# A change to a kernel

A Trainium2 kernel in Tile. Each change is traced through the code before it is run; then its result is given, and at the end why.

## The inputs

From the reference program:

~~~python
D_MODEL = 2048
BATCH = 1
SEQ = 256
DEPTH = 1
ATTN_WIDTH = D_MODEL // 2
HEAD_DIM_ATTN = 128
N_HEADS_ATTN = ATTN_WIDTH // HEAD_DIM_ATTN
DILATION_PATTERNS = ((128, 1), (512, 4), (2048, 16))
RET_WIDTH = D_MODEL // 2
N_HEADS_RET = 4
RET_V_DIM = RET_WIDTH // N_HEADS_RET
RET_QK_DIM = RET_V_DIM // 2
RET_CHUNK = 128
MIX_WIDTH = ATTN_WIDTH + RET_WIDTH
IN_SPLIT_SIZES = (ATTN_WIDTH, ATTN_WIDTH, ATTN_WIDTH, ATTN_WIDTH,
                  N_HEADS_RET * RET_QK_DIM, N_HEADS_RET * RET_QK_DIM, RET_WIDTH, RET_WIDTH)
IN_PROJ_WIDTH = sum(IN_SPLIT_SIZES)
IN_SPLIT_IDX = tuple(int(i) for i in np.cumsum(IN_SPLIT_SIZES)[:-1])
NORM_EPS = 1e-6
MASK_VALUE = -1e30
DEPTH_2 = 2
N_A = DEPTH_2 // 2
N_B = DEPTH_2 - N_A
A_QK_DIM = 128
A_V_DIM = 2 * A_QK_DIM
A_HEADS = D_MODEL // A_V_DIM
A_WIDTH = A_HEADS * A_V_DIM
B_HEAD_DIM = 128
B_HEADS = D_MODEL // B_HEAD_DIM
B_WIDTH = B_HEADS * B_HEAD_DIM
BLOCK = 128
NEG = -1e30
EPS = 1e-5
_drawn_inputs = setup_inputs
def setup_inputs(seed=0):
    out = dict(first_inputs(seed))
    for name, value in second_inputs(seed + 1).items():
        if name != "x":
            out[name + "_2"] = value
    return out
def setup_inputs(seed=0):
    import zlib
    import numpy as np
    out = dict(_drawn_inputs(seed))
    spreads = {}
    factors = {'norm_gain': 8.0,
     'b_ada': 3.62,
     'final_gain': 2.694,
     'b_mod_2': 5.839,
     'a_lam_k2_2': 8.0,
     'a_subln_g_2': 8.0,
     'kv_b_mod_2': 8.0}
    for name, (base, spread) in spreads.items():
        noise = np.random.default_rng([zlib.crc32(name.encode()), seed]).standard_normal(out[name].shape)
        drawn = base * np.exp(spread * noise) if base else spread * noise
        out[name] = __import__('jax').numpy.asarray(drawn.astype(out[name].dtype))
    for name, factor in factors.items():
        out[name] = (out[name] * factor).astype(out[name].dtype)
    return out
~~~

## The kernel

This version passes the check below. Parts that the changes do not touch are left out, as marked.

~~~python
import math
from contextlib import ExitStack
import concourse.bass as bass
import concourse.tile as tile
from concourse import mybir
from concourse.masks import make_identity
from concourse._compat import with_exitstack
F32 = mybir.dt.float32
F32R = mybir.dt.float32r
I32 = mybir.dt.int32
AF = mybir.ActivationFunctionType
ALU = mybir.AluOpType
AX = mybir.AxisListType
P = 128
S = 256
D = 2048
KT = 16
CW = 1024
NEG = -1e30
HUGE = 1e34
QS = 128.0 ** -0.5
ALPHA = 4.0 ** 0.25
LAM_INIT = 0.8 - 0.6 * math.exp(0.0)
RAW_BUFS = 7
# ... lines 25 to 48 stand in the diff
    nc = tc.nc
    PSUM = bass.MemoryType.PSUM
    cst = ctx.enter_context(tc.tile_pool(name="cst", bufs=1))
    stp = ctx.enter_context(tc.tile_pool(name="stp", bufs=SPLIT_BUFS))
    hyp = ctx.enter_context(tc.tile_pool(name="hyp", bufs=HY_BUFS))
    blkp = ctx.enter_context(tc.tile_pool(name="blkp", bufs=15))
    tmp = ctx.enter_context(tc.tile_pool(name="tmp", bufs=2))
    drp = ctx.enter_context(tc.tile_pool(name="drp", bufs=1, space=bass.MemoryType.DRAM))
    pacc = ctx.enter_context(tc.tile_pool(name="pacc", bufs=4, space=PSUM))
    psd = ctx.enter_context(tc.tile_pool(name="psd", bufs=4, space=PSUM))
    pfree = {"ps": 4, "s": 4, "pT": 2, "bias": 2, "hy": HY_BUFS, "blk": 15}
    users = {}
    cnt = [0]
    def uid(s):
        cnt[0] += 1
        return f"{s}{cnt[0]}"
    def ptile():
        return psd.tile([P, 512], F32, tag="ps", name=uid("ps"))
    def blk():
        assert pfree["blk"] > 0
        pfree["blk"] -= 1
        return blkp.tile([P, CW], F32, tag="blk", name=uid("blk"))
    def need_blk(n_):
        return ("wait", lambda: pfree["blk"] >= n_)
    def done(name, n_, total):
        users[name] = users.get(name, 0) + 1
        if users[name] == total:
            pfree["blk"] += n_
    def t_(shape, tag, bufs=2, dt=F32):
        return tmp.tile(shape, dt, tag=tag, name=uid(tag), bufs=bufs)
    def c_(shape, name, dt=F32):
        return cst.tile(shape, dt, tag=name, name=name)
    V, AC, PE, GP = nc.vector, nc.scalar, nc.tensor, nc.gpsimd
    def mm(o, l, r, start, stop):
        PE.matmul(o, l, r, start=start, stop=stop, skip_group_check=True)
    def rsqrt(y, v, n):
        t = t_([P, n], "rsq")
        yi = y.bitcast(I32)
        V.tensor_scalar(yi, v.bitcast(I32), 1, None, op0=ALU.logical_shift_right)
        V.tensor_scalar(yi, yi, -1, 0x5F3759DF, op0=ALU.mult, op1=ALU.add)
        for _ in range(3):
            V.scalar_tensor_tensor(t, y, -0.5, y, op0=ALU.mult, op1=ALU.mult)
            V.tensor_tensor(t, t, v, op=ALU.mult)
            V.scalar_tensor_tensor(y, t, 1.5, y, op0=ALU.add, op1=ALU.mult)
    class Sched:
        def __init__(self):
            self.act, self.queue, self.width, self.freed = [], [], WIDTH, 0
        def add(self, gen, front=False):
            if front:
                self.act.insert(0, [gen, None])
            else:
                self.queue.append(gen)
# ... lines 101 to 135 left out
                return ptile() if arg == "ps" else True
# ... lines 137 to 148 left out
        def until(self, cond):
            n = 0
            while not cond():
                self.tick()
                n += 1
                assert n < 400, "stuck"
    sched = Sched()
    ready = set()
    def when(*keys):
        return ("wait", lambda: all(k in ready for k in keys))
    ident = c_([P, P], "ident")
    make_identity(nc, ident)
    ones = c_([P, P], "ones")
# ... lines 162 to 165 left out
    vc, v1, v2, v3 = c_([P, 32], "vc"), c_([P, 80], "v1"), c_([P, P], "v2"), c_([P, P], "v3")
    cth, cact = c_([P, 32], "cth"), c_([P, 32], "cact")
# ... lines 168 to 179 left out
        AC.activation(cth, vc, AF.Tanh, scale=0.5)
        V.scalar_tensor_tensor(cact, cth, 1.0, vc, op0=ALU.add, op1=ALU.mult)
        V.tensor_scalar(cact, cact, 0.5, None, op0=ALU.mult)
# ... lines 183 to 199 left out
        for i, nm in enumerate(("a_lam_q1_2", "a_lam_k1_2", "a_lam_q2_2", "a_lam_k2_2")):
# ... lines 201 to 207 left out
        return stp.tile([P, CW], F32, tag="raw", name=uid("raw"), bufs=RAW_BUFS)
    xT = c_([P, KT, S], "xT")
    ss = c_([P, 4], "ss")
    rst = c_([P, 512], "rst")
# ... lines 212 to 218 left out
        AC.activation(t, t, AF.Square, accum_out=ss[:, 2 * ti + hf : 2 * ti + hf + 1])
# ... lines 220 to 227 left out
    def broadcast_cols(cols, dst):
        nn = len(cols)
        dg = t_([P, 512], "s", 4)
        for i, c in enumerate(cols):
            V.tensor_scalar(dg[:, i * P : (i + 1) * P], ident, c, None, op0=ALU.mult)
        pb = ptile()
        mm(pb[:, 0 : nn * P], ones, dg[:, 0 : nn * P], True, True)
        AC.copy(dst[:, 0 : nn * P], pb[:, 0 : nn * P])
# ... lines 236 to 238 left out
        for _ in range(4):
# ... lines 240 to 261 left out
        for _ in range(4):
# ... lines 263 to 305 left out
        p_, n_ = shape
# ... lines 307 to 311 left out
        V.tensor_scalar(u, e, 2.0, None, op0=ALU.add)
        V.reciprocal(u, u)
        V.tensor_tensor(u, u, e, op=ALU.mult)
        V.tensor_tensor(e, u, u, op=ALU.mult)
# ... lines 316 to 319 left out
        V.tensor_tensor(w, w, u, op=ALU.mult)
        V.tensor_scalar(u, x, 0.0, None, op0=ALU.min)
# ... lines 322 to 324 left out
    subc = c_([P, 2], "subc")
# ... lines 326 to 338 left out
        V.tensor_scalar(afg, fgain, ALPHA, None, op0=ALU.mult)
# ... lines 340 to 351 left out
        V.tensor_scalar(lam, lam, LAM_INIT, None, op0=ALU.add)
    A1, B1 = c_([P, KT], "A1"), c_([P, KT], "B1")
    A2, B2 = c_([P, KT], "A2"), c_([P, KT], "B2")
    A3, B3 = c_([P, KT], "A3"), c_([P, KT], "B3")
    A4, B4 = c_([P, KT], "A4"), c_([P, KT], "B4")
    g1c, g2c = c_([P, KT], "g1c"), c_([P, KT], "g2c")
# ... lines 358 to 382 left out
        for kt in range(4 * i, 4 * i + 4):
# ... lines 384 to 403 left out
    def mod_ss(w, ccol, A, B, bshift, bscale, gain, beta, key, i):
        v = w.rearrange("(k p) (g n) -> k p g n", p=P, n=D)
        def src(kt):
            return v[kt, :, 0:2, i * 512 : (i + 1) * 512]
        return Slice(src, ccol, lambda sl: shift_scale(sl, i, A, B, bshift, bscale, gain, beta, (key, i)))
    def mod_gate(w, ccol, i, done, row=None):
# ... lines 410 to 414 left out
    ss1 = [mod_ss(w_ada, 0, A1, B1, lambda: bada[:, 0:16], lambda: bada[:, 16:32], lambda: ngain, None, "h1", i)
           for i in range(4)]
    ss2 = [mod_ss(wm0, 16, A2, B2, lambda: v2[:, 0:16], lambda: v2[:, 16:32], lambda: fgain, None, "h2", i)
           for i in range(4)]
    ss3 = [mod_ss(wkv, 16, A3, B3, lambda: v2[:, 96:112], lambda: v2[:, 112:128], lambda: v3[:, 0:16],
                  lambda: v3[:, 16:32], "h3", i) for i in range(4)]
    ss4 = [mod_ss(wm1, 16, A4, B4, lambda: v2[:, 48:64], lambda: v2[:, 64:80], lambda: v3[:, 0:16],
                  lambda: v3[:, 16:32], "h4", i) for i in range(4)]
    gt1 = [mod_gate(w_ada, 0, i, lambda sl, i=i: gate_cols(sl, i, g1c, lambda: bada[:, 32:48], "g1")) for i in range(2)]
    gt2 = [mod_gate(wm0, 16, i, lambda sl, i=i: gate_cols(sl, i, g2c, lambda: v2[:, 32:48], "g2")) for i in range(2)]
    gt3 = [mod_gate(wm1, 16, i, lambda sl, i=i: gate_rows(sl, i),
                    a["b_mod_2"][1:2, 2 * D + i * CW : 2 * D + (i + 1) * CW]) for i in range(2)]
    H = {}
    def hy_tile():
# ... lines 429 to 460 stand in the diff
        def more():
            rest()
            AC.activation(x, x, AF.Identity, bias=ab0[:, kt : kt + 1], scale=ag0[:, kt : kt + 1])
            ready.add(("xa", kt))
        return more
    makers = {"h1": make_h1, "h2": make_h2, "h3": make_h3, "h4": make_h4}
    def need_h(key, kt):
        if (key, kt) not in H:
            if key[0] == "h":
                sched.until(lambda: (key, kt) in ready)
                makers[key](kt)()
            else:
                sched.until(lambda: (key, kt) in H)
# ... lines 474 to 502 stand in the diff
            o = r.banks[0][:, 0:S]
            mm(o, hi[:, w], h[:, 0, :], ck.first and j == 0, False)
            mm(o, hi[:, w], h[:, 1, :], False, False)
            mm(o, lo[:, w], h[:, 0, :], False, ck.last and j == 7)
# ... lines 507 to 559 stand in the diff
            AC.activation(s[:, cs], s[:, cs], AF.Exp, bias=mx[:, i : i + 1], accum_out=sm[:, i : i + 1])
    def biased(s, pscore, bias, groups, mx):
        for cs, i in groups:
            V.tensor_tensor_reduce(s[:, cs], pscore[:, cs], bias[:, cs], 1.0, -3.0e38, ALU.add, ALU.max,
                                   mx[:, i : i + 1])
    FULL = [(slice(0, 256), 0), (slice(256, 512), 1)]
    CAUS = [(slice(0, 256), 0), (slice(256, 384), 1)]
    def gate_feat(kt_key, o, z):
        y = t_([P, S], "w1", W1)
        V.scalar_tensor_tensor(y, o, 0.5, z, op0=ALU.mult, op1=ALU.mult)
        hy = hy_tile()
        AC.copy(hy[:, 0, :], y)
        V.tensor_tensor(hy[:, 1, :], y, hy[:, 0, :].bitcast(F32), op=ALU.subtract)
        H[kt_key] = hy
    def dilated_head(h):
        yield when("dl", "ka", "qa")
        cs = slice((h % 4) * S, (h % 4 + 1) * S)
        q, k = T["qa"][h // 4][:, cs], T["ka"][h // 4][:, cs]
        sc = yield ("get", "ps")
        for ti in range(2):
# ... lines 580 to 622 left out
    def dilated_gate(h):
        yield when("za", ("dil", h))
        yield ("wait", lambda: pfree["hy"] > 0)
        cs = slice((h % 4) * S, (h % 4 + 1) * S)
# ... lines 627 to 632 left out
        for ti, o in ((0, o0), (1, o1)):
# ... lines 634 to 638 left out
        V.tensor_scalar(dst, dst, 0.5, None, op0=ALU.mult)
# ... lines 640 to 643 left out
        cs = slice(h * S, (h + 1) * S)
        q, k = T["qkr"][0][:, cs], T["qkr"][1][:, cs]
        sc = yield ("get", "ps")
# ... lines 647 to 656 left out
        V.tensor_tensor(w, w, s, op=ALU.add)
        yield
        V.scalar_tensor_tensor(s, sc, QS, w, op0=ALU.mult, op1=ALU.mult)
# ... lines 660 to 664 left out
        for ti in range(2):
# ... lines 666 to 674 left out
    def tok_gate(o, rs, z, keys, col):
        yield ("get", "s")
        y = t_([P, 512], "s", 4)
        for ti in range(2):
# ... lines 679 to 689 left out
        yield ("wait", lambda: pfree["hy"] > 1)
        for b in range(2):
            hy = hy_tile()
            src = tr[:, b * S : (b + 1) * S]
# ... lines 694 to 701 left out
        yield ("free", "ps")
    def ret_gate(h):
        yield when("zr", ("ret", h))
        cs = slice(h * S, (h + 1) * S)
        yield from tok_gate([T["qkr"][0][:, cs], T["qkr"][1][:, cs]], rs_ret[:, 2 * h : 2 * h + 2],
                            [T["zr"][0][:, cs], T["zr"][1][:, cs]], [("y1", 8 + 2 * h), ("y1", 9 + 2 * h)], None)
# ... lines 708 to 835 stand in the diff
    def causal_transpose(tr, s):
        for i, c in enumerate((256, 0, 128)):
            PE.transpose(tr[:, i * P : (i + 1) * P], s[:, c : c + P], ident)
    def diff_head(h):
        r_ = h // 4
        yield when(f"dq{r_}", f"dk{r_}", "cz", "cols")
        hh = h % 4
# ... lines 843 to 858 left out
        for m in range(2):
            for cs, i in CAUS:
                AC.activation(s[m][:, cs], s[m][:, cs], AF.Exp, bias=mx[:, 2 * m + i : 2 * m + i + 1],
                              scale=slope, accum_out=sm[:, 2 * m + i : 2 * m + i + 1])
        V.reciprocal(sm, sm)
        V.tensor_scalar(sm[:, 2:4], sm[:, 2:4], lam, None, op0=ALU.mult)
        for cs, i in CAUS:
# ... lines 866 to 883 left out
        cs = slice(hh * S, (hh + 1) * S)
        mm(ov[:, 0:S], pT[:, 0:P], v[0][:, cs], True, True)
        mm(ov[:, S : 2 * S], pT[:, P : 2 * P], v[0][:, cs], True, False)
        mm(ov[:, S : 2 * S], pT[:, 2 * P : 3 * P], v[1][:, cs], False, True)
        done(f"dv{r_}", 2, 4)
        yield ("free", "pT")
        yield
        rows_rms(ov, rs_dif[:, 2 * h : 2 * h + 2], 1e-5, S, qs_[:, base : base + S], qs_[:, base + S : base + 2 * S])
        yield ("free", "ps")
# ... lines 893 to 914 stand in the diff
    def evac_zf(r):
        sched.until(lambda: pfree["blk"] >= 1)
        ft["t"] = blk()
# ... lines 918 to 927 stand in the diff
        logsig(lf, zfs, [16, S])
        V.tensor_tensor_scan(F, ones[0:16, 0:1].to_broadcast([16, S]), lf, 0.0, op0=ALU.mult, op1=ALU.add)
        V.tensor_scalar(lf, F, -1.0, None, op0=ALU.mult)
        nc.sync.dma_start(fdr, lf)
        yield
        pt = yield ("get", "ps")
        for ti in range(2):
            PE.transpose(pt[:, ti * 16 : (ti + 1) * 16], F[:, ti * P : (ti + 1) * P], ident[0:16, 0:16])
        yield
        V.tensor_copy(Fc.rearrange("p t h -> p (t h)"), pt[:, 0:32])
        yield ("free", "ps")
# ... lines 939 to 946 stand in the diff
        yield ("get", "bias")
        nf = t_([P, S], "w1", W1)
        nc.sync.dma_start(nf, fdr[h, :].partition_broadcast(P))
        bias = t_([P, 384], "bias")
        yield
        AC.activation(bias[:, 0:256], nf, AF.Identity, bias=Fc[:, 1, h : h + 1])
        AC.activation(bias[:, 256:384], nf[:, 0:P], AF.Identity, bias=Fc[:, 0, h : h + 1])
        hh = h % 8
        cs = slice((hh % 4) * S, (hh % 4 + 1) * S)
        q, k = T[f"fq{r_}"][hh // 4][:, cs], T[f"fk{r_}"][hh // 4][:, cs]
        sc = yield ("get", "ps")
# ... lines 958 to 987 left out
        mm(ov[:, P:S], v[1][:, c], pT[:, S : S + P], False, True)
        done(f"fv{r_}", 2, 8)
        yield ("free", "pT")
        yield
        AC.copy(q, ov[:, 0:S])
        yield ("free", "ps")
# ... lines 994 to 1005 stand in the diff
        yield ("wait", lambda: all(("xa", kt) in ready for kt in range(KT)) and "late" in ready)
        for i in range(2):
            for ti in range(2):
                yield need_blk(1)
                xk[ti, i] = blk()
# ... lines 1011 to 1026 left out
    def evac_out(rng_i):
        def f(r):
            sched.until(lambda: ("g3", rng_i) in ready and ("xk", rng_i) in ready)
            for b in range(4):
                ti, hf = b // 2, b % 2
                cs = slice(hf * 512, (hf + 1) * 512)
                t = t_([P, 512], "th")
                x = xk[ti, rng_i][:, cs]
                V.tensor_tensor(t, r.banks[b], gbc[rng_i][:, cs], op=ALU.mult)
                V.tensor_tensor(x, x, t, op=ALU.add)
                V.bn_stats(bst[:, ti, rng_i * 2 + hf, :], x)
                if rng_i == 1 and hf == 1:
                    finish(ti)
# ... lines 1040 to 1055 left out
    gpos["o3"] = len(gi)
    for i in range(2):
        add_range(a["b_w_out_2"][0], i * CW, list(range(KT)), "tok", "y3", evac_out(i))
    gpos["end"] = len(gi)
    plan = []
    def spread(slices, g0, g1):
# ... lines 1062 to 1076 stand in the diff
    n_ = 0
    for kt in range(KT):
        stream.append(("M", ss1[0], kt))
        if kt == 1:
            stream.append(("D", load_1))
            stream.append(("F", use_1))
# ... lines 1083 to 1089 left out
    for g, ck in enumerate(gi):
# ... lines 1091 to 1094 left out
        if g == 4:
            stream.append(("D", load_2))
            stream.append(("F", lambda: sched.add(columns(), front=True)))
    assert p_ == len(plan)
    dma_at = [0]
    use_at = [0]
    prepped = [-1]
# ... lines 1102 to 1108 stand in the diff
            if it[0] in "DF":
                if it[0] == "D":
                    it[1]()
                dma_at[0] += 1
                continue
            if held[0] == RAW_BUFS:
                break
            t = raw()
            held[0] += 1
            if it[0] == "X":
                nc.sync.dma_start(t, xw[:, it[1], it[2] * CW : (it[2] + 1) * CW])
# ... lines 1120 to 1162 stand in the diff
            it[1]()
            return
        t = raws.pop(i)
        if it[0] == "X":
# ... lines 1167 to 1188 stand in the diff
            lo = stp.tile([P, CW], F32R, tag="lo", name=uid("lo"))
            if ck.kind == "zf":
                src = t[:, 0:128].rearrange("p (k n) -> p k n", k=8)
                hv = hi.rearrange("p (k n) -> p k n", k=8)[:, :, 0:16]
                lv = lo.rearrange("p (k n) -> p k n", k=8)[:, :, 0:16]
# ... lines 1194 to 1197 left out
            else:
                AC.copy(hi, t)
                rest = begin_h(g - LEAD) if g >= LEAD else []
# ... lines 1201 to 1224 left out
    for h in range(8):
        sched.add(diff_gate(h))
    sched.add(forget())
    for h in range(16):
        sched.add(fox_head(h))
    for h in range(16):
# ... lines 1231 to 1237 stand in the diff
        drop.setdefault(g, []).append(key)
# ... lines 1239 to 1248 stand in the diff
        if g == gpos["o3"] - 16:
# ... lines 1250 to 1258 stand in the diff
            r.evac(r)
        sched.tick()
_INS = ["x", "c", "norm_gain", "w_ada", "b_ada", "w_in", "w_out", "ret_decay_logit_f", "ret_decay_logit_b",
        "final_gain", "c_2", "w_mod_2", "b_mod_2", "ln_g_2", "ln_b_2", "a_w_in_2", "a_w_out_2", "a_lam_q1_2",
        "a_lam_k1_2", "a_lam_q2_2", "a_lam_k2_2", "a_subln_g_2", "kv_w_mod_2", "kv_b_mod_2", "kv_w_2", "kv_b_f_2",
# ... lines 1264 to 1280 left out
~~~

## The check

Each version is built for the chip and then run in the instruction-level simulator with its race detector on. The run must end, and the outputs must be finite and agree with the reference within bounds. A version can fail by a data race, a semaphore race, a deadlock, NaN or inf, wrong values, a read of memory that it has not written, or a refusal by the build. The simulator fills memory that was never written with NaN and refuses most reads of bytes that still belong to an earlier tile. Tile gives a tile its slot at its first write; tiles of one tag take their slots in the order in which the code first writes them, while other ready work may be reordered; a deadlock over slots is found when the kernel is built.

## Change 1, to the kernel above

~~~diff
--- before.py
+++ after.py
@@ -25,24 +25,28 @@
 SPLIT_BUFS = 3
 HY_BUFS = 18
 LEAD = 2
-PE_SLICES = lambda ss1, gt1, ss2, gt2, ss3, ss4: []
 WIDTH = 4
 W1 = 5
 HLEAD = 2
-PE_LAG = -1
-PHASES2, NPH2 = ((0, 8), (8, 16)), 4
-PHASES = ((0, 4), (4, 8), (8, 16))
+SEGS1 = ((range(7), 0, 4), (range(7), 4, 8), (range(7), 8, 16))
+SEGS2 = ((range(4), 0, 8), (range(4), 8, 16), (range(4, 8), 0, 16))
+SEGS3 = ((range(4), 0, 16),)
+SEGS4 = ((range(4), 0, 16),)
+PLAN = (("ss1", 1, 4, "p", 0, "p", 52), ("gt1", 0, 2, "p", 56, "o1", 10), ("ss2", 0, 2, "o1", -4, "a", -5),
+        ("ss2", 2, 4, "a", 0, "a", 28), ("gt2", 0, 2, "a", 32, "a", 60), ("ss3", 0, 4, "a", 60, "b", -16),
+        ("ss4", 0, 1, "b", -16, "b", -4), ("ss4", 1, 4, "b", 4, "b2", -4), ("gt3", 0, 1, "b2", 8, "o3", -4),
+        ("gt3", 1, 2, "o3", 0, "o3", 20))
 class Slice:
     def __init__(self, src, ccol, done, row=None):
         self.src, self.ccol, self.done, self.row = src, ccol, done, row
         self.acc = None
-        self.pe = False
 class Chunk:
-    def __init__(self, src, kt, rng, first, last, kind):
-        self.src, self.kt, self.rng, self.first, self.last, self.kind = src, kt, rng, first, last, kind
+    def __init__(self, src, kts, rng, first, last, kind):
+        self.src, self.kts, self.rng, self.first, self.last, self.kind = src, kts, rng, first, last, kind
+        self.width = CW // len(kts)
 class Range:
-    def __init__(self, kind, evac, act):
-        self.kind, self.evac, self.act = kind, evac, act
+    def __init__(self, kind, evac, act, nb):
+        self.kind, self.evac, self.act, self.nb = kind, evac, act, nb
         self.banks = None
 @with_exitstack
 def two_block_kernel(ctx: ExitStack, tc: tile.TileContext, a: dict, out: bass.AP):
@@ -429,32 +433,39 @@
         assert pfree["hy"] > 0
         pfree["hy"] -= 1
         return hyp.tile([P, 2, S], F32R, tag="hy", name=uid("hy"))
-    def affine_split(key, t, A, B, kt):
+    def affine_split(key, t, A, B, kt, fast=False):
         h = hy_tile()
         hf = t_([P, S], "w1", W1)
         H[key, kt] = h
+        sc, bi = A[:, kt : kt + 1], B[:, kt : kt + 1]
         def rest():
-            AC.activation(hf, t, AF.Identity, bias=B[:, kt : kt + 1], scale=A[:, kt : kt + 1])
-            AC.copy(h[:, 0, :], hf)
+            if fast:
+                AC.activation(h[:, 0, :], t, AF.Identity, bias=bi, scale=sc)
+            AC.activation(hf, t, AF.Identity, bias=bi, scale=sc)
+            if not fast:
+                AC.copy(h[:, 0, :], hf)
             V.tensor_tensor(h[:, 1, :], hf, h[:, 0, :].bitcast(F32), op=ALU.subtract)
         return rest
     def make_h1(kt):
         t = t_([P, S], "w1", W1)
         V.tensor_tensor(t, xT[:, kt, :], rst[:, 0:S], op=ALU.mult)
         return affine_split("h1", t, A1, B1, kt)
-    def make_h2(kt):
+    def make_h2(kt, rs=None):
         t = t_([P, S], "w1", W1)
-        V.tensor_tensor(t, xT[:, kt, :], rst[:, 0:S], op=ALU.mult)
-        rest = affine_split("h2", t, A2, B2, kt)
+        V.tensor_tensor(t, xT[:, kt, :], rst[:, 0:S] if rs is None else rs, op=ALU.mult)
+        rest = affine_split("h2", t, A2, B2, kt, rs is not None)
         def more():
             rest()
             AC.activation(xT[:, kt, :], t, AF.Copy, scale=afg[:, kt : kt + 1])
         return more
-    def make_h3(kt):
+    def center_h3(kt):
+        V.tensor_tensor(xT[:, kt, :], xT[:, kt, :], rst[:, S : 2 * S], op=ALU.add)
+    def make_h3(kt, rs=None):
         x = xT[:, kt, :]
-        V.tensor_tensor(x, x, rst[:, 0:S], op=ALU.mult)
-        V.tensor_tensor(x, x, rst[:, S : 2 * S], op=ALU.add)
-        return affine_split("h3", x, A3, B3, kt)
+        if rs is None:
+            center_h3(kt)
+        V.tensor_tensor(x, x, rst[:, 0:S] if rs is None else rs, op=ALU.mult)
+        return affine_split("h3", x, A3, B3, kt, rs is not None)
     def make_h4(kt):
         x = xT[:, kt, :]
         rest = affine_split("h4", x, A4, B4, kt)
@@ -474,29 +485,37 @@
     def begin_h(g):
         rest = []
         for c2 in gi[g : g + 1 + HLEAD]:
-            k2 = (c2.rng.act, c2.kt)
-            if c2.kind != "zf" and k2[0] == stage[0] and k2 not in H and k2 in ready and pfree["hy"] > 0 and len(rest) < 2:
-                rest.append(makers[k2[0]](c2.kt))
+            for kt in c2.kts:
+                k2 = (c2.rng.act, kt)
+                if (c2.kind != "zf" and k2[0] == stage[0] and k2 not in H and k2 in ready and pfree["hy"] > 0
+                        and len(rest) < 2):
+                    rest.append(makers[k2[0]](kt))
         return rest
     def mm_feat(r, ck, hi, lo):
-        h = H[r.act, ck.kt]
-        for f in range(8):
-            o = r.banks[f // 2][:, (f % 2) * S : (f % 2 + 1) * S]
-            w = slice(f * P, (f + 1) * P)
-            mm(o, hi[:, w], h[:, 0, :], ck.first and f % 2 == 0, False)
-            mm(o, hi[:, w], h[:, 1, :], False, False)
-            mm(o, lo[:, w], h[:, 0, :], False, ck.last)
+        for j, kt in enumerate(ck.kts):
+            h = H[r.act, kt]
+            for f in range(ck.width // P):
+                o = r.banks[f // 2][:, (f % 2) * S : (f % 2 + 1) * S]
+                w = slice(j * ck.width + f * P, j * ck.width + (f + 1) * P)
+                mm(o, hi[:, w], h[:, 0, :], ck.first and j == 0 and f % 2 == 0, False)
+                mm(o, hi[:, w], h[:, 1, :], False, False)
+                mm(o, lo[:, w], h[:, 0, :], False, ck.last and kt == ck.kts[-1])
     def mm_tok(r, ck, hi, lo):
-        h = H[r.act, ck.kt]
-        for b in range(4):
-            tk = slice((b // 2) * P, (b // 2 + 1) * P)
-            w = slice((b % 2) * 512, (b % 2 + 1) * 512)
-            mm(r.banks[b], h[:, 0, tk], hi[:, w], ck.first, False)
-            mm(r.banks[b], h[:, 0, tk], lo[:, w], False, False)
-            mm(r.banks[b], h[:, 1, tk], hi[:, w], False, ck.last)
+        n_ = min(ck.width, 512)
+        for j, kt in enumerate(ck.kts):
+            h = H[r.act, kt]
+            for ti in range(2):
+                tk = slice(ti * P, (ti + 1) * P)
+                for c in range(ck.width // n_):
+                    e = (ti * ck.width + c * n_) // 512
+                    o0 = (ti * ck.width + c * n_) % 512
+                    o = r.banks[e][:, o0 : o0 + n_]
+                    w = slice(j * ck.width + c * n_, j * ck.width + (c + 1) * n_)
+                    mm(o, h[:, 0, tk], hi[:, w], ck.first and j == 0 and o0 == 0, False)
+                    mm(o, h[:, 0, tk], lo[:, w], False, False)
+                    mm(o, h[:, 1, tk], hi[:, w], False, ck.last and kt == ck.kts[-1])
     def mm_zf(r, ck, hi, lo):
-        for j in range(8):
-            kt = ck.kt + j
+        for j, kt in enumerate(ck.kts):
             need_h(r.act, kt)
             h = H[r.act, kt]
             w = slice(j * P, (j + 1) * P)
@@ -507,53 +526,50 @@
     stream = []
     gi = []
     stage = [""]
-    def add_range(w, c0, kts, kind, act, evac):
-        r = Range(kind, evac, act)
-        for n_, kt in enumerate(kts):
-            gi.append(Chunk(w[kt * P : (kt + 1) * P, c0 : c0 + CW], kt, r, n_ == 0, n_ == len(kts) - 1, kind))
-    def store_copy(slots, scale=1.0, key=None):
-        def f(r):
-            for b in range(4):
-                AC.activation(slots[b // 2][:, (b % 2) * 512 : (b % 2 + 1) * 512], r.banks[b], AF.Copy, scale=scale)
-            if key:
-                ready.add(key)
-        return f
+    def add_range(w, c0, kts, kind, act, evac, per=1):
+        n_ = CW // per
+        r = Range(kind, evac, act, 4 // per)
+        wv = w.rearrange("(k p) n -> p k n", p=P)
+        for i in range(0, len(kts), per):
+            k = kts[i : i + per]
+            gi.append(Chunk(wv[:, k[0] : k[0] + per, c0 : c0 + n_], k, r, i == 0, i + per == len(kts), kind))
+    def add_segs(w, ranges, segs, act, evac):
+        for idx, k0, k1 in segs:
+            for i in idx:
+                name, c0, kind, scale = ranges[i]
+                add_range(w, c0, list(range(k0, k1)), kind, act, evac(name, scale, k0 == 0, k1 == KT))
     def gate_bank(dst):
         th = t_([P, 512], "th")
         AC.activation(th, dst, AF.Tanh, scale=0.5)
         V.scalar_tensor_tensor(dst, th, 1.0, dst, op0=ALU.add, op1=ALU.mult)
     T = {}
     w_in = a["w_in"][0]
-    R1 = [("ka", 1024, "feat", 1.0), ("qa", 0, "feat", QS), ("va", 2048, "tok", 1.0), ("qkr", 4096, "feat", 1.0),
+    QS2 = [QS * 2.0 ** (h + 1) for h in range(8)]
+    R1 = [("ka", 1024, "feat", 1.0), ("qa", 0, "feat", QS2), ("va", 2048, "tok", 1.0), ("qkr", 4096, "feat", 1.0),
           ("vr", 5120, "tok", 1.0), ("za", 3072, "feat", 1.0), ("zr", 6144, "tok", 1.0)]
-    def evac1(name, ph, scale):
+    def proj_evac(name, scale, first, last):
         def f(r):
-            if ph == 0:
+            if first:
                 sched.until(lambda: pfree["blk"] >= 2)
                 T[name] = [blk(), blk()]
-            n_ = 512 if scale == 1.0 else S
-            for e in range(4 * 512 // n_):
-                b, o = e * n_ // 512, e * n_ % 512
-                c = e * n_ % CW
+            n_ = 512 if not isinstance(scale, list) else 2048 // len(scale)
+            for e in range(2048 // n_):
+                b, o, c = e * n_ // 512, e * n_ % 512, e * n_ % CW
                 src, dst = r.banks[b][:, o : o + n_], T[name][b // 2][:, c : c + n_]
-                sc = scale if scale == 1.0 else scale * 2.0 ** (e + 1)
-                if ph == 0:
+                sc = scale[e] if isinstance(scale, list) else scale
+                if first:
                     AC.activation(dst, src, AF.Copy, scale=sc)
                 elif sc != 1.0:
                     V.scalar_tensor_tensor(dst, src, sc, dst, op0=ALU.mult, op1=ALU.add)
                 else:
                     V.tensor_tensor(dst, src, dst, op=ALU.add)
-            if ph == len(PHASES) - 1:
-                if name[0] == "z":
-                    for b in range(4):
-                        gate_bank(T[name][b // 2][:, (b % 2) * 512 : (b % 2 + 1) * 512])
+                if last and name[0] in "zg" and (o + n_) % 512 == 0:
+                    gate_bank(T[name][b // 2][:, (b % 2) * 512 : (b % 2 + 1) * 512])
+            if last:
                 ready.add(name)
         return f
-    gpos = {}
-    for ph, (k0, k1) in enumerate(PHASES):
-        gpos["p", ph] = len(gi)
-        for name, c0, kind, scale in R1:
-            add_range(w_in, c0, list(range(k0, k1)), kind, "h1", evac1(name, ph, scale))
+    gpos = {"p": 0}
+    add_segs(w_in, R1, SEGS1, "h1", proj_evac)
     def softmax_tail(s, groups, mx, sm, base=0):
         V.tensor_scalar(mx, mx, -1.0, None, op0=ALU.mult)
         for cs, i in groups:
@@ -708,128 +724,161 @@
         done("qkr", 2, 4)
         done("zr", 2, 4)
     sums = {}
-    def residual(r, rng_i, g, b):
-        k0 = rng_i * 8 + 2 * b
-        for j in range(2):
-            x = xT[:, k0 + j, :]
-            V.scalar_tensor_tensor(x, r.banks[b][:, j * S : (j + 1) * S], g[:, k0 + j : k0 + j + 1], x,
-                                   op0=ALU.mult, op1=ALU.add)
-        return xT[:, k0 : k0 + 2, :], k0 == 0
+    def residual(r, k0, g):
+        for b in range(r.nb):
+            for j in range(2):
+                k = k0 + 2 * b + j
+                x = xT[:, k, :]
+                V.scalar_tensor_tensor(x, r.banks[b][:, j * S : (j + 1) * S], g[:, k : k + 1], x,
+                                       op0=ALU.mult, op1=ALU.add)
+    def pair(k0, b):
+        return xT[:, k0 + 2 * b : k0 + 2 * b + 2, :].rearrange("p k t -> p (k t)")
+    def diag(dst, col, on_act=False):
+        if on_act:
+            AC.activation(dst, ident, AF.Copy, scale=col)
+        else:
+            V.tensor_scalar(dst, ident, col, None, op0=ALU.mult)
     def token_cols(Sx, o, first=True, last=True, zero=True):
         for ti in range(2):
             for j in range(2):
                 mm(o[:, ti * P : (ti + 1) * P], Sx[:, j * S + ti * P : j * S + (ti + 1) * P], ones,
                    first and ti == 0 and j == 0 and zero, last and j == 1)
-    def evac_rms(rng_i):
+    def evac_rms(k0):
+        last = k0 == KT - 2
         def f(r):
-            sched.until(lambda: ("g1", rng_i) in ready)
-            if rng_i == 0:
-                sched.until(lambda: pfree["blk"] >= 1)
+            sched.until(lambda: ("g1", k0 // 8) in ready)
+            residual(r, k0, g1c)
+            if k0 == 0:
                 sums["s2"] = blk()[:, 0:512]
+                sched.add(more(r), front=True)
+                return
             S2 = sums["s2"]
-            if rng_i == 1:
+            if last:
                 po = ptile()
                 token_cols(S2, po, True, False)
-            for b in range(4):
-                x, first = residual(r, rng_i, g1c, b)
-                xf = x.rearrange("p k t -> p (k t)")
-                if rng_i == 1:
-                    sq = t_([P, 512], "s", 4)
-                    AC.activation(sq, xf, AF.Square)
-                    token_cols(sq, po, False, b == 3)
-                elif first:
+                sq = t_([P, 512], "s", 4)
+                AC.activation(sq, pair(k0, 0), AF.Square)
+                token_cols(sq, po, False, True)
+                v = c_([P, 2], "vv1")
+                y = c_([P, 2], "rr1")
+                V.tensor_scalar(v, po[:, 0:256:128], 1.0 / D, 1e-6, op0=ALU.mult, op1=ALU.add)
+                rsqrt(y, v, 2)
+                dg = t_([P, 512], "s", 4)
+                diag(dg[:, 0:P], y[:, 0:1])
+                diag(dg[:, P:S], y[:, 1:2], True)
+                pb = ptile()
+                mm(pb[:, 0:S], ones, dg[:, 0:S], True, True)
+                for kt in range(2):
+                    if ("h2", kt) in ready:
+                        makers["h2"](kt, pb[:, 0:S])()
+                AC.copy(rst[:, 0:S], pb[:, 0:S])
+                pfree["blk"] += 1
+            else:
+                sched.add(more(r), front=True)
+        def more(r):
+            S2 = sums["s2"]
+            for b in range(r.nb):
+                yield
+                xf = pair(k0, b)
+                if k0 == 0 and b == 0:
                     AC.activation(S2, xf, AF.Square)
                 else:
                     sq = t_([P, 512], "th")
                     AC.activation(sq, xf, AF.Square)
                     V.tensor_tensor(S2, S2, sq, op=ALU.add)
-            if rng_i == 1:
-                v = c_([P, 2], "vv1")
-                y = c_([P, 2], "rr1")
-                V.tensor_scalar(v, po[:, 0:256:128], 1.0 / D, 1e-6, op0=ALU.mult, op1=ALU.add)
-                rsqrt(y, v, 2)
-                broadcast_cols([y[:, 0:1], y[:, 1:2]], rst)
-                pfree["blk"] += 1
         return f
-    def evac_ln(rng_i):
+    def evac_ln(k0):
+        last = k0 == KT - 2
         def f(r):
-            sched.until(lambda: ("g2", rng_i) in ready)
-            if rng_i == 0:
-                sched.until(lambda: pfree["blk"] >= 2)
+            sched.until(lambda: ("g2", k0 // 8) in ready and (k0 == 0 or "m0" in ready))
+            residual(r, k0, g2c)
+            if k0 == 0:
+                t = blk()
                 sums["m0"] = blk()[:, 0:S]
-                t = blk()
                 sums["s1"], sums["s2"] = t[:, 0:512], t[:, 512:1024]
+            if not last:
+                sched.add(more(r), front=True)
+                return
+            S1, S2 = sums["s1"], sums["s2"]
+            po = ptile()
+            token_cols(S1, po, True, False)
+            token_cols(S2, po[:, 256:512], True, False, False)
+            xf = pair(k0, 0)
+            sq = t_([P, 512], "s", 4)
+            AC.activation(sq, xf, AF.Square)
+            token_cols(xf, po, False, True)
+            token_cols(sq, po[:, 256:512], False, True)
+            md = c_([P, 2], "md")
+            v = c_([P, 2], "vv2")
+            y = c_([P, 2], "rr2")
+            w = c_([P, 2], "ww2")
+            V.tensor_scalar(md, po[:, 0:256:128], -1.0 / D, None, op0=ALU.mult)
+            dg = t_([P, 512], "s", 4)
+            pb = [ptile(), ptile()]
+            for i in range(2):
+                diag(dg[:, S + i * P : S + (i + 1) * P], md[:, i : i + 1], True)
+            mm(pb[0][:, 0:S], ones, dg[:, S : 2 * S], True, True)
+            AC.copy(rst[:, S : 2 * S], pb[0][:, 0:S])
+            V.tensor_tensor(w, md, md, op=ALU.mult)
+            V.tensor_scalar(v, po[:, 256:512:128], 1.0 / D, 1e-5, op0=ALU.mult, op1=ALU.add)
+            V.tensor_tensor(v, v, w, op=ALU.subtract)
+            rsqrt(y, v, 2)
+            diag(dg[:, 0:P], y[:, 0:1])
+            diag(dg[:, P:S], y[:, 1:2], True)
+            mm(pb[1][:, 0:S], ones, dg[:, 0:S], True, True)
+            first = [kt for kt in range(2) if ("h3", kt) in ready]
+            for kt in first:
+                center_h3(kt)
+            for kt in first:
+                makers["h3"](kt, pb[1][:, 0:S])()
+            AC.copy(rst[:, 0:S], pb[1][:, 0:S])
+            pfree["blk"] += 2
+        def more(r):
             m0, S1, S2 = sums["m0"], sums["s1"], sums["s2"]
-            if rng_i == 1:
-                po = ptile()
-                token_cols(S1, po, True, False)
-                token_cols(S2, po[:, 256:512], True, False, False)
-            for b in range(4):
-                x, first = residual(r, rng_i, g2c, b)
-                if first:
-                    pm = ptile()
-                    for j in range(2):
-                        mm(pm[:, 0:S], ones, xT[:, j, :], j == 0, j == 1)
-                    AC.activation(m0, pm[:, 0:S], AF.Copy, scale=1.0 / S)
-                V.tensor_tensor(x, x, m0[:, None, :].to_broadcast([P, 2, S]), op=ALU.subtract)
-                xf = x.rearrange("p k t -> p (k t)")
-                if rng_i == 1:
-                    sq = t_([P, 512], "s", 4)
-                    AC.activation(sq, xf, AF.Square)
-                    token_cols(xf, po, False, b == 3)
-                    token_cols(sq, po[:, 256:512], False, b == 3)
-                elif first:
+            sub = lambda xf: V.tensor_tensor(xf.rearrange("p (k t) -> p k t", k=2),
+                                             xf.rearrange("p (k t) -> p k t", k=2),
+                                             m0[:, None, :].to_broadcast([P, 2, S]), op=ALU.subtract)
+            if k0 == 0:
+                yield
+                yield
+                pm = yield ("get", "ps")
+                for j in range(2):
+                    mm(pm[:, 0:S], ones, xT[:, j, :], j == 0, j == 1)
+                yield
+                AC.activation(m0, pm[:, 0:S], AF.Copy, scale=1.0 / S)
+                yield ("free", "ps")
+                yield
+                for b in range(4):
+                    sub(pair(8, b))
+                    if b % 2:
+                        yield
+                ready.add("m0")
+            for b in range(r.nb):
+                yield
+                xf = pair(k0, b)
+                if k0 == 0:
+                    sub(xf)
+                if k0 == 0 and b == 0:
                     V.tensor_copy(S1, xf)
                     AC.activation(S2, xf, AF.Square)
                 else:
                     sq = t_([P, 512], "th")
                     AC.activation(sq, xf, AF.Square)
                     V.tensor_tensor(S1, S1, xf, op=ALU.add)
+                    yield
                     V.tensor_tensor(S2, S2, sq, op=ALU.add)
-            if rng_i == 1:
-                md = c_([P, 2], "md")
-                v = c_([P, 2], "vv2")
-                y = c_([P, 2], "rr2")
-                w = c_([P, 2], "ww2")
-                V.tensor_scalar(md, po[:, 0:256:128], 1.0 / D, None, op0=ALU.mult)
-                V.tensor_tensor(w, md, md, op=ALU.mult)
-                V.tensor_scalar(v, po[:, 256:512:128], 1.0 / D, 1e-5, op0=ALU.mult, op1=ALU.add)
-                V.tensor_tensor(v, v, w, op=ALU.subtract)
-                rsqrt(y, v, 2)
-                V.scalar_tensor_tensor(w, md, -1.0, y, op0=ALU.mult, op1=ALU.mult)
-                broadcast_cols([y[:, 0:1], y[:, 1:2], w[:, 0:1], w[:, 1:2]], rst)
-                pfree["blk"] += 2
         return f
+    def add_out(w, act, evac):
+        add_range(w, 0, list(range(KT)), "feat", act, evac(0))
+        for k0 in (8, 10, 12, 14):
+            add_range(w, k0 * P, list(range(KT)), "feat", act, evac(k0), 4)
     gpos["o1"] = len(gi)
-    for i in range(2):
-        add_range(a["w_out"][0], i * CW, list(range(KT)), "feat", "y1", evac_rms(i))
+    add_out(a["w_out"][0], "y1", evac_rms)
     wa = a["a_w_in_2"][0]
-    def evac2(name, kind, scale=1.0, first=True, last=True):
-        def f(r):
-            if first:
-                sched.until(lambda: pfree["blk"] >= 2)
-                T[name] = [blk(), blk()]
-            for b in range(4):
-                dst = T[name][b // 2][:, (b % 2) * 512 : (b % 2 + 1) * 512]
-                sc = scale[b] if isinstance(scale, list) else scale
-                if first:
-                    AC.activation(dst, r.banks[b], AF.Copy, scale=sc)
-                else:
-                    V.scalar_tensor_tensor(dst, r.banks[b], sc, dst, op0=ALU.mult, op1=ALU.add)
-                if kind == "z":
-                    gate_bank(dst)
-            if last:
-                ready.add(name)
-        return f
     gpos["a"] = len(gi)
-    QS2 = [QS * 2.0 ** (h + 1) for h in range(8)]
-    R2 = [("v0", 4096, "tok", 1.0), ("v1", 5120, "tok", 1.0), ("q0", 0, "feat", QS2[0:4]), ("k0", 2048, "feat", 1.0),
-          ("q1", 1024, "feat", QS2[4:8]), ("k1", 3072, "feat", 1.0), ("g0", 6144, "tok", 1.0), ("g1", 7168, "tok", 1.0)]
-    for k0, k1 in PHASES2:
-        for name, c0, kind, scale in R2[0:NPH2]:
-            add_range(wa, c0, list(range(k0, k1)), kind, "h2", evac2("d" + name, "", scale, k0 == 0, k1 == KT))
-    for name, c0, kind, scale in R2[NPH2:]:
-        add_range(wa, c0, list(range(KT)), kind, "h2", evac2("d" + name, "z" if name[0] == "g" else "", scale))
+    R2 = [("dv0", 4096, "tok", 1.0), ("dv1", 5120, "tok", 1.0), ("dq0", 0, "feat", QS2[0:4]), ("dk0", 2048, "feat", 1.0),
+          ("dq1", 1024, "feat", QS2[4:8]), ("dk1", 3072, "feat", 1.0), ("gd0", 6144, "tok", 1.0), ("gd1", 7168, "tok", 1.0)]
+    add_segs(wa, R2, SEGS2, "h2", proj_evac)
     def causal_scores(sc, q, k):
         mm(sc[:, 0:256], q[:, P : 2 * P], k, True, True)
         mm(sc[:, 256:384], q[:, 0:P], k[:, 0:P], True, True)
@@ -893,22 +942,21 @@
         ready.add(("dif", h))
     def diff_gate(h):
         r_, hh = h // 4, h % 4
-        yield when(f"dg{r_}", ("dif", h))
+        yield when(f"gd{r_}", ("dif", h))
         base = (hh % 2) * 512
         o = T[f"dq{r_}"][hh // 2]
         cs = slice(hh * S, (hh + 1) * S)
         yield from tok_gate([o[:, base : base + S], o[:, base + S : base + 2 * S]], rs_dif[:, 2 * h : 2 * h + 2],
-                            [T[f"dg{r_}"][0][:, cs], T[f"dg{r_}"][1][:, cs]], [("y2", 2 * h), ("y2", 2 * h + 1)], subc)
+                            [T[f"gd{r_}"][0][:, cs], T[f"gd{r_}"][1][:, cs]], [("y2", 2 * h), ("y2", 2 * h + 1)], subc)
         done(f"dq{r_}", 2, 4)
-        done(f"dg{r_}", 2, 4)
+        done(f"gd{r_}", 2, 4)
     gpos["o2"] = len(gi)
-    for i in range(2):
-        add_range(a["a_w_out_2"][0], i * CW, list(range(KT)), "feat", "y2", evac_ln(i))
+    add_out(a["a_w_out_2"][0], "y2", evac_ln)
     kvw = a["kv_w_2"]
     wb = a["b_w_in_2"][0]
     gpos["b"] = len(gi)
-    for name, c0, kind in (("fv0", 2048, "tok"), ("fv1", 3072, "tok"), ("fk0", 0, "feat"), ("fk1", 1024, "feat")):
-        add_range(kvw, c0, list(range(KT)), kind, "h3", evac2(name, ""))
+    R3 = [("fv0", 2048, "tok", 1.0), ("fv1", 3072, "tok", 1.0), ("fk0", 0, "feat", 1.0), ("fk1", 1024, "feat", 1.0)]
+    add_segs(kvw, R3, SEGS3, "h3", proj_evac)
     Fc = c_([P, 2, 16], "Fc")
     ft = {}
     fdr = drp.tile([16, S], F32, tag="fdr", name="fdr")
@@ -918,10 +966,10 @@
         zfs = ft["t"][0:16, 0:S]
         AC.activation(zfs, r.banks[0][0:16, 0:S], AF.Identity, bias=bfc)
         ready.add("zf")
-    rz = Range("zf", evac_zf, "h3")
+    rz = Range("zf", evac_zf, "h3", 1)
     kvz = kvw.rearrange("(k p) n -> p k n", p=P)
     for j in range(2):
-        gi.append(Chunk(kvz[:, 8 * j : 8 * j + 8, 4096:4112], 8 * j, rz, j == 0, j == 1, "zf"))
+        gi.append(Chunk(kvz[:, 8 * j : 8 * j + 8, 4096:4112], list(range(8 * j, 8 * j + 8)), rz, j == 0, j == 1, "zf"))
     def forget():
         yield when("zf")
         zfs, F, lf = (ft["t"][0:16, i * S : (i + 1) * S] for i in range(3))
@@ -939,8 +987,8 @@
         pfree["blk"] += 1
         ready.add("F")
     gpos["b2"] = len(gi)
-    for name, c0, scale in (("fq0", 0, QS), ("fq1", 1024, QS), ("fg0", 2048, 1.0), ("fg1", 3072, 1.0)):
-        add_range(wb, c0, list(range(KT)), "feat", "h4", evac2(name, "z" if name[1] == "g" else "", scale))
+    R4 = [("fq0", 0, "feat", QS), ("fq1", 1024, "feat", QS), ("gf0", 2048, "feat", 1.0), ("gf1", 3072, "feat", 1.0)]
+    add_segs(wb, R4, SEGS4, "h4", proj_evac)
     def fox_head(h):
         r_ = h // 8
         yield when("F", f"fq{r_}", f"fk{r_}")
@@ -994,12 +1042,12 @@
         ready.add(("fox", h))
     def fox_gate(h):
         r_, hh = h // 8, h % 8
-        yield when(f"fg{r_}", ("fox", h))
+        yield when(f"gf{r_}", ("fox", h))
         yield ("wait", lambda: pfree["hy"] > 0)
         cs = slice((hh % 4) * S, (hh % 4 + 1) * S)
-        gate_feat(("y3", h), T[f"fq{r_}"][hh // 4][:, cs], T[f"fg{r_}"][hh // 4][:, cs])
+        gate_feat(("y3", h), T[f"fq{r_}"][hh // 4][:, cs], T[f"gf{r_}"][hh // 4][:, cs])
         done(f"fq{r_}", 2, 8)
-        done(f"fg{r_}", 2, 8)
+        done(f"gf{r_}", 2, 8)
     xk = {}
     lnr = {}
     def tok_residual():
@@ -1062,15 +1110,9 @@
         items = [(sl, kt) for sl in slices for kt in range(KT)]
         for n_, it in enumerate(items):
             plan.append((g0 + (g1 - g0) * n_ / len(items), it))
-    for sl in PE_SLICES(ss1, gt1, ss2, gt2, ss3, ss4):
-        sl.pe = True
-    spread(ss1[1:4], gpos["p", 0], gpos["p", 2] - 4)
-    spread(gt1 + ss2[0:2], gpos["p", 2], gpos["a"] - 5)
-    spread(ss2[2:4], gpos["a"], gpos["a"] + 28)
-    spread(gt2 + ss3 + ss4[0:1], gpos["a"] + 32, gpos["b"] - 6)
-    spread(ss4[1:4], gpos["b"] + 4, gpos["b2"] - 4)
-    spread(gt3[0:1], gpos["b2"] + 8, gpos["o3"] - 4)
-    spread(gt3[1:2], gpos["o3"], gpos["o3"] + 24)
+    sls = {"ss1": ss1, "ss2": ss2, "ss3": ss3, "ss4": ss4, "gt1": gt1, "gt2": gt2, "gt3": gt3}
+    for nm, i0, i1, g0, o0, g1, o1 in PLAN:
+        spread(sls[nm][i0:i1], gpos[g0] + o0, gpos[g1] + o1)
     plan.sort(key=lambda t: t[0])
     stream.append(("D", load_c))
     stream.append(("F", use_c))
@@ -1102,7 +1144,6 @@
     raws = {}
     parts = {}
     held = [0]
-    late_mm = []
     def issue():
         while dma_at[0] < len(stream):
             it = stream[dma_at[0]]
@@ -1120,43 +1161,19 @@
             elif it[0] == "M":
                 s_ = it[1].src(it[2])
                 nc.sync.dma_start(t.rearrange("p (g n) -> p g n", n=s_.shape[-1]) if len(s_.shape) == 3 else t, s_)
-            elif it[1].kind == "zf":
-                nc.sync.dma_start(t[:, 0:128].rearrange("p (k n) -> p k n", k=8), it[1].src)
             else:
-                nc.sync.dma_start(t, it[1].src)
+                n_ = it[1].src.shape
+                nc.sync.dma_start(t[:, 0 : n_[1] * n_[2]].rearrange("p (k n) -> p k n", k=n_[1]), it[1].src)
             raws[dma_at[0]] = t
             dma_at[0] += 1
-    def mod_pe(sl, kt, t):
-        if sl.acc is None:
-            sched.until(lambda: pfree["ps"] > 0)
-            pfree["ps"] -= 1
-            sl.bank = ptile()
-            sl.acc = True
-            V.memset(sl.bank, 0.0)
-        c = cact[:, sl.ccol + kt : sl.ccol + kt + 1]
-        for hf in range(2):
-            g = 2 * (kt % 2) + hf
-            mm(sl.bank[32 * g : 32 * g + 1, :], c, t[:, hf * 512 : (hf + 1) * 512], kt < 2, kt >= KT - 2)
+    def mod_done(sl):
+        yield from sl.done(sl)
         held[0] -= 1
-        if kt == KT - 1:
-            sched.add(mod_pe_done(sl), front=True)
-    def mod_pe_done(sl):
-        yield
-        yield ("get", "bias")
-        sl.acc = t_([P, 512], "bias")
-        AC.copy(sl.acc, sl.bank)
-        yield ("free", "ps")
-        yield
-        yield from sl.done(sl)
-        yield ("free", "bias")
+        issue()
     def consume():
         i = use_at[0]
         use_at[0] += 1
         it = stream[i]
-        while it[0] in "XMG" and i not in raws:
-            assert late_mm
-            mod_pe(*late_mm.pop(0)[1:])
-            issue()
         if it[0] == "D":
             return
         if it[0] == "F":
@@ -1167,22 +1184,21 @@
             use_x(t, it[1], it[2])
         elif it[0] == "M":
             sl, kt = it[1], it[2]
-            if sl.pe:
-                late_mm.append((prepped[0] + PE_LAG, sl, kt, t))
-                issue()
-                return
             if kt == 0:
-                sl.acc = tmp.tile([P, CW], F32, tag="acc", name=uid("acc"), bufs=2)
+                sl.acc = tmp.tile([P, CW], F32, tag="acc", name=uid("acc"), bufs=1)
                 if sl.row is not None:
                     GP.memset(sl.acc, 0.0)
                     GP.dma_start(sl.acc[0:1, :], sl.row)
             c = cact[:, sl.ccol + kt : sl.ccol + kt + 1]
             if kt == 0 and sl.row is None:
                 V.tensor_scalar(sl.acc, t, c, None, op0=ALU.mult)
+            elif kt < KT - 1:
+                V.scalar_tensor_tensor(sl.acc, t, c, sl.acc, op0=ALU.mult, op1=ALU.add)
             else:
-                V.scalar_tensor_tensor(sl.acc, t, c, sl.acc, op0=ALU.mult, op1=ALU.add)
-            if kt == KT - 1:
-                sched.add(sl.done(sl), front=True)
+                V.scalar_tensor_tensor(t, t, c, sl.acc, op0=ALU.mult, op1=ALU.add)
+                sl.acc = t
+                sched.add(mod_done(sl), front=True)
+                return
         else:
             ck, g = it[1], it[2]
             hi = stp.tile([P, CW], F32R, tag="hi", name=uid("hi"))
@@ -1231,7 +1247,7 @@
         sched.add(fox_gate(h))
     last_use = {}
     for g, ck in enumerate(gi):
-        for kt in range(ck.kt, ck.kt + (8 if ck.kind == "zf" else 1)):
+        for kt in ck.kts:
             last_use[ck.rng.act, kt] = g
     drop = {}
     for key, g in last_use.items():
@@ -1239,10 +1255,6 @@
     for g, ck in enumerate(gi):
         while prepped[0] < min(g + LEAD, len(gi) - 1):
             consume()
-        while len(late_mm) > 1 and late_mm[1][0] <= g:
-            for _ in range(2):
-                mod_pe(*late_mm.pop(0)[1:])
-            issue()
         r = ck.rng
         if r.act[0] == "h":
             stage[0] = r.act
@@ -1250,9 +1262,10 @@
             ready.add("late")
             sched.add(tok_residual(), front=True)
         if ck.kind != "zf":
-            need_h(r.act, ck.kt)
+            for kt in ck.kts:
+                need_h(r.act, kt)
         if r.banks is None:
-            r.banks = [pacc.tile([P, 512], F32, tag="acc", name=uid("pa")) for _ in range(1 if ck.kind == "zf" else 4)]
+            r.banks = [pacc.tile([P, 512], F32, tag="acc", name=uid("pa")) for _ in range(r.nb)]
         mms[ck.kind](r, ck, *parts.pop(g))
         pfree["hy"] += len(drop.get(g, ()))
         if ck.last:
~~~

### Trace

1. The diff, hunk by hunk.
 - Header: `PE_SLICES`, `PE_LAG` and `PHASES` go; `SEGS1..4` and `PLAN` come. `Chunk` takes `kts` and gets `width`; `Range` takes `nb`.
 - `affine_split`, `make_h2`, `make_h3`: a `fast` path reads t and a `rs` operand in PSUM; h3 is centred, then scaled.
 - `begin_h`, `mm_feat`, `mm_tok`, `mm_zf`: loops over `ck.kts`.
 - `add_range(per)`, `add_segs`, `proj_evac`: one evacuator, tag blk.
 - `residual`, `evac_rms`, `evac_ln`, `add_out`: first 1024 columns as one range with 4 banks, then four ranges of one bank with per=4; statistics in generators.
 - `dg*`/`fg*` become `gd*`/`gf*`.
 - `issue`, `mod_done`, `consume`: the PE slice path goes; `acc` has bufs=1; the last step writes into raw tile t and returns `held` later.
 - Main loop: `late_mm` goes; `need_h` per kt; banks by `r.nb`.

2. Chunk shapes. With per=4, `n_ = 256`, `src = wv[:, k0:k0+4, c0:c0+256]` is [128,4,256]; `t[:, 0:1024]` viewed with k=4 matches. With per=1 it is [128,1,1024]. For zf, src is [128,8,16] and the target `t[:, 0:128]`, k=8. The zf width is 1024//8 = 128, which agrees with `w = slice(j * P, ...)`. This closes.

3. `mm_feat` with per=4: width 256, f in 0..1, bank `r.banks[0]`, halves 0 and 256. Chunk 0, j=0, f=0: start on columns 0:256 clears bits across the bank; f=1 has start False, finds clear bits and overwrites. j=1, f=0: `ck.first and j == 0` is False, so it accumulates. Weight slice for j=3, f=1 is 896:1024. With per=1: j=0, f=0..7, as before. PSUM rules in the Trainium skill: at most one `first_mm` per bank × quadrant among groups open there at once, later groups overwrite where bits are clear. Right.

4. `mm_tok` is only used with per=1: width 1024, n_=512, ti=0 c=0 gives e=0, ti=1 c=1 gives e=3; o0=0 always, start per bank. `e` equals the former b. Right.

5. `add_segs`: SEGS1 visits seven ranges three times: 0..4, 4..8, 8..16. first is k0==0, last is k1==16. The old phases were the same. SEGS2: (0..3, 0:8), (0..3, 8:16), (4..7, 0:16), as R2[0:4] and R2[4:]. `proj_evac` with an 8-list: n_=256, e=7 gives b=3, o=256, c=768, slot 1. QS2[e] equals QS*2^(e+1). For a 4-list n_=512. Scale QS for fq: n_=512, sc=QS. The former fq passed QS too. Gate: `name[0] in "zg"`; za, zr, gd, gf match; n_=512 so every piece gates. Names va, vr, dv, fv do not. On the right, "dg" names would have missed, but all users were renamed: `diff_gate` reads `gd{r_}`, `fox_gate` `gf{r_}`. tok_gate takes z as an argument.

6. `gpos`: PLAN uses p 52: formerly gpos["p",2]-4 = 56-4. SEGS1 first two: 7*4*2=56. Agrees. "p" 56 equals the old start. The end is "o1"+10; then ss2[0:2] from o1-4 to a-5. o1 through a was 32 chunks; now 16 + 4*4 = 32. Same. gt2 a+32..a+60, ss3 from a+60 to b-16, ss4[0] b-16..b-4. a through o2 is 4*8+4*8+4*16=128; o2 through b is 32.

7. Deadline of each slice: h2 affine slices ss2[0:2] finish at a-5 with done generators front-queued; `need_h` spins `sched.until` on ready. gt1 done by o1+10, needed at the evacuation of o1+15. gt2 ends by a+60, before o2. Overlap: gt1 items (o1-ish) interleave with ss2[0:2] items from o1-4 to o1+10. Question: with `acc` bufs=1, do two slices live at once deadlock? gt1[1] runs over p~108..o1+10. o1 follows 7*(4+4+8)=112 chunks, so g0 = 56, g1 = 122; 32 items, step 2.06; gt1[1] has positions 89..120. ss2[0] has positions from 108 to a-5=139, 32 items, step 0.97: kt 0 at 108. So at plan position 108, ss2[0] writes its first acc while gt1[1] still has items at about 109.6..119.9.

8. Tracing that: ss2[0] kt=0 runs `sl.acc = tmp.tile(..., tag="acc", bufs=1)` and `V.tensor_scalar(sl.acc, t, c, ...)`. This is the second acc tile's first write; it needs the slot of gt1[1].acc. That slot is released after all accessors of gt1[1].acc, including the `scalar_tensor_tensor(sl.acc, t, c, sl.acc)` steps and the last one reading it into t. Those are later in program order on the vector engine, at kt ≥ 10. Does anything let them go first? Other ready work may be reordered, but this kernel is traced under `tc.manual_schedule()`, so the scheduler cannot place gt1[1]'s later steps ahead. Their inputs are raw tiles, tag raw, bufs 7, first-written in code order by `issue`.

9. Raw tiles: gt1's remaining items need raw tiles allocated later than ss2[0]'s. The number of raws held is 7, across M items of both slices and the G weight chunks. ss2[0] kt=0's raw slot is only released once its tensor_scalar has run, which waits on acc. ss2[0]'s kt=1.. also wait on it: about 11 to 12 ss2 items lie between positions 108 and 119.9. These need raw slots in order; with 7 slots, each ss2 raw pins a slot until acc is freed. The 7th such pinned raw arrives at about position 108+6*0.97 = 113.8, while gt1[1] still has items at about 116, 118 and 120. Their raws need a slot in order behind the pinned ones: the last gt1 raw waits for a slot, slots wait for ss2's steps, these wait for acc, acc waits for gt1's last step. That is a cycle.

10. Check of positions. `spread(items)` gives g0+(g1-g0)*n/len. "o1",-4 for ss2 start: gpos["o1"]=112, start 108. "o1",10 for gt1 end: 122; the last item n=31 sits at 56+66*31/32=119.9. ss2 end: a=144, minus 5 = 139; step 31/32. Items of ss2 up to 119.9: n=0..12, thirteen items. Thirteen exceed the seven raws. `plan.sort` on t[0] interleaves them. The left-out lines 1083-1094 consume plan in order, asserted by `p_ == len(plan)`.

11. Could mapping of the entries differ? PLAN tuple is ("gt1",0,2,"p",56,"o1",10): two slices in one spread, sequential inside. ("ss2",0,2,"o1",-4,...). Old plan joined them as one spread, `gt1 + ss2[0:2]`, hence sequential, and had bufs=2. Other PLAN entries: ss1 ends 52 before 56; ss2[2:4] starts at a after a-5; gt2 a+32 after a+28; ss3 starts at a+60, gt2's end; ss4 follows on. Only gt1/ss2 overlap. Whether gt1's tail and ss2's head overlap rests on o1-4 < o1+10, which is plain.

12. Remaining: the last step writes t in place elementwise over its own input, same step, one vector op, and frees acc. `fast`: VectorE takes xT and one PSUM input, legal. In `evac_ln`, md is negated, so `center_h3` adds -mean; scaling follows. `held` is returned in `mod_done`.

13. Forecast: arithmetic and PSUM rewrites hold; the single acc slot under two interleaved slices closes a slot cycle with the raw ring, found when slots are assigned at build.

Verdict before the run: it deadlocks (chance of passing: 10 in 100).

### Result

The version deadlocked.

~~~text
DeadlockException: Deadlock detected!
Tile acc729_4060 (needed by I-4061, InstTensorScalarPtr from kernel.py::1194) is waiting for a slot of tag 'acc' of pool 'tmp' (bufs=1); all of that tag's slots are held by acc575_3276.
Tile raw730_4062 (needed by I-4063, InstDMACopy from kernel.py::1163) is waiting for a slot of tag 'raw' of pool 'stp' (bufs=7); all of that tag's slots are held by raw679_3847, raw682_3853, raw690_3905, raw712_3993, raw715_3999, raw727_4043, raw728_4058.
If the tiles on a line above must be live at the same time, raise bufs= for their tag or give some of them another tag.
  line 1289, in kernel: with tile.TileContext(nc) as tc:
~~~

## Trying a fix

Steps 7 to 10 found this: `acc575_3276` is the accumulator of `gt1[1]`, `acc729_4060` that of `ss2[0]`, and `raw730_4062` waits behind the seven held raw tiles. The overlap between "o1" - 4 and "o1" + 10 in `PLAN` must go; `gt1` can end where `ss2` starts.

~~~diff
--- before.py
+++ after.py
@@ -33,5 +33,5 @@
 SEGS3 = ((range(4), 0, 16),)
 SEGS4 = ((range(4), 0, 16),)
-PLAN = (("ss1", 1, 4, "p", 0, "p", 52), ("gt1", 0, 2, "p", 56, "o1", 10), ("ss2", 0, 2, "o1", -4, "a", -5),
+PLAN = (("ss1", 1, 4, "p", 0, "p", 52), ("gt1", 0, 2, "p", 56, "o1", -4), ("ss2", 0, 2, "o1", -4, "a", -5),
         ("ss2", 2, 4, "a", 0, "a", 28), ("gt2", 0, 2, "a", 32, "a", 60), ("ss3", 0, 4, "a", 60, "b", -16),
         ("ss4", 0, 1, "b", -16, "b", -4), ("ss4", 1, 4, "b", 4, "b2", -4), ("gt3", 0, 1, "b2", 8, "o3", -4),
~~~

The 32 items of `gt1` now run from 56 to 106.4 and `ss2[0]` starts at 108, so the slices follow one another and `bufs=1` serves them. No other `PLAN` entries overlap. No space is added, and the gate columns come earlier than their use. The denser stream of 1.625 chunks per item is a small risk; a larger one is a second fault in the rewritten evacuations, which the simulator had not reached. Chance of passing: 77 in 100.

The patched version passed the check.

The run confirms that the patch, not run on a chip, cures the fault for the check: acc keeps one slot and the overlap is gone. It gives up the interleaving of `gt1` with the head of `ss2`; starting `ss2` only where `gt1` ends, or a second acc slot, are other places to mend. "is the accumulator of `gt1[1]`" is inferred from positions; the message names no slice.

## Why change 1 failed

The rule that decides comes from the section on the check and the message: a slot is granted at first write, in code order per tag, and the build refuses a cycle over slots.

Before the change two things protected these lines: acc had `bufs=2`, and `gt1 + ss2[0:2]` stood in one `spread`, so one slice ended before the next began.

On a chip. The build stops while the instructions are being ordered, so no program exists and nothing reaches a chip.

The trace in hindsight. The forecast was right. Steps 7 and 8 decided it: two live slices on one acc slot. The patched version, which separates only the slices' spans, passed and bears this out.

Step 7, "gt1[1] runs over p~108..o1+10", is false: it begins at 89, as that step later writes. Step 7, "ss2[0] has positions from 108 to a-5=139", is false: that span holds both slices, and ss2[0] ends near 122.5.

Step 9, "The 7th such pinned raw arrives at about position 108+6*0.97 = 113.8", is false as the way the ring fills: all seven held raws are named before acc729, and raw730, the next name, already waits.

The message does not say which items the seven held raw tiles belong to, so the link from them back to the last step of `gt1[1]` is inferred.

The message bears out step 8's answer about reordering. Steps 7 and 10 took the use of `plan` in order from left-out lines.

To carry over. When a change cuts an accumulator tag to one slot, compute from the schedule's start and end positions whether two accumulations overlap.
